# Attention score products issued in pairs of query blocks with a half-depth correction matmul, and the SBUF ring sizes re-balanced to pay for it

A Trainium2 kernel in Tile, reviewed for correctness before it was run.

## The reference

~~~python
import jax, jax.numpy as jnp
from jax import lax
import numpy as np
D_MODEL = 1024
BATCH = 1
SEQ = 2048
DEPTH = 1
CHUNK = 64
N_META = 16
D_CONV = D_MODEL // 2
N_SB_HEADS = 8
SB_HEAD_DIM = 64
D_SB = N_SB_HEADS * SB_HEAD_DIM
D_MIX = D_CONV + D_SB
CONV_WIDTH = 31
Q_BLOCK = 128
D_IN_PROJ = 3 * D_CONV + 4 * D_SB
RMS_EPS = 1e-6
LN_EPS = 1e-5
kernel_name = "hymba_conformer_stickbreaking_trunk"
def rms_norm(x, g):
    xf = x.astype(jnp.float32)
    y = xf * lax.rsqrt(jnp.mean(xf * xf, axis=-1, keepdims=True) + RMS_EPS)
    return (y * g.astype(jnp.float32)).astype(x.dtype)
def layer_norm(x, g, b):
    xf = x.astype(jnp.float32)
    mu = jnp.mean(xf, axis=-1, keepdims=True)
    var = jnp.mean(jnp.square(xf - mu), axis=-1, keepdims=True)
    y = (xf - mu) * lax.rsqrt(var + LN_EPS)
    return (y * g.astype(jnp.float32) + b.astype(jnp.float32)).astype(x.dtype)
def causal_depthwise_conv(x, w, b):
    c = x.shape[-1]
    y = lax.conv_general_dilated(
        x, w.astype(x.dtype)[:, None, :],
        window_strides=(1,), padding=[(CONV_WIDTH - 1, 0)],
        dimension_numbers=("NWC", "WIO", "NWC"), feature_group_count=c)
    return y + b.astype(x.dtype)
def stick_breaking_attention(q, k, v):
    bsz, seq_len, n_heads, head_dim = q.shape
    lp = -(-seq_len // Q_BLOCK) * Q_BLOCK
    pad = ((0, 0), (0, lp - seq_len), (0, 0), (0, 0))
    q, k, v = (jnp.pad(t, pad).transpose(0, 2, 1, 3) for t in (q, k, v))
    n_blocks = lp // Q_BLOCK
    q_blocks = q.reshape(bsz, n_heads, n_blocks, Q_BLOCK, head_dim).transpose(2, 0, 1, 3, 4)
    key_pos = jnp.arange(lp)
    scale = head_dim ** -0.5
    def one_block(args):
        q_blk, blk = args
        z = jnp.einsum("bhqd,bhkd->bhqk", q_blk, k).astype(jnp.float32) * scale
        q_pos = blk * Q_BLOCK + jnp.arange(Q_BLOCK)
        visible = key_pos[None, :] < q_pos[:, None]
        log_stay = jnp.where(visible, jax.nn.log_sigmoid(-z), 0.0)
        tail = lax.cumsum(log_stay, axis=3, reverse=True) - log_stay
        a = jnp.where(visible, jnp.exp(jax.nn.log_sigmoid(z) + tail), 0.0)
        return jnp.einsum("bhqk,bhkd->bhqd", a.astype(v.dtype), v)
    out = lax.map(one_block, (q_blocks, jnp.arange(n_blocks)))
    out = out.transpose(1, 0, 3, 2, 4).reshape(bsz, lp, n_heads, head_dim)
    return out[:, :seq_len]
def hybrid_layer(h, pre_g, post_g, w_in, conv_w, conv_b, conv_ln_g, conv_ln_b, w_pw2, b_pw2, w_out):
    bsz, seq_len, _ = h.shape
    u = rms_norm(h, pre_g)
    proj = u @ w_in.astype(u.dtype)
    glu_a, glu_b, conv_gate, q, k, v, sb_gate = jnp.split(
        proj, np.cumsum([D_CONV, D_CONV, D_CONV, D_SB, D_SB, D_SB]).tolist(), axis=-1)
    c = glu_a * jax.nn.sigmoid(glu_b)
    c = causal_depthwise_conv(c, conv_w, conv_b)
    c = jax.nn.silu(layer_norm(c, conv_ln_g, conv_ln_b))
    c = c @ w_pw2.astype(c.dtype) + b_pw2.astype(c.dtype)
    c = c * jax.nn.silu(conv_gate)
    heads = lambda t: t.reshape(bsz, seq_len, N_SB_HEADS, SB_HEAD_DIM)
    s = stick_breaking_attention(heads(q), heads(k), heads(v)).reshape(bsz, seq_len, D_SB)
    s = s * jax.nn.silu(sb_gate)
    mixed = jnp.concatenate([c, s], axis=-1) @ w_out.astype(h.dtype)
    return h + rms_norm(mixed, post_g)
def setup_inputs(seed: int = 0) -> dict:
    key = jax.random.key(seed)
    ks = jax.random.split(key, 12)
    f32 = jnp.float32
    nrm = lambda k, shape, s: jax.random.normal(k, shape, f32) * s
    return {
        "x": nrm(ks[0], (BATCH, SEQ, D_MODEL), 1.0),
        "meta_tokens": nrm(ks[1], (N_META, D_MODEL), 1.0),
        "pre_norm_g": 1.0 + nrm(ks[2], (DEPTH, D_MODEL), 0.02),
        "post_norm_g": 1.0 + nrm(ks[3], (DEPTH, D_MODEL), 0.02),
        "w_in": nrm(ks[4], (DEPTH, D_MODEL, D_IN_PROJ), D_MODEL ** -0.5),
        "conv_w": nrm(ks[5], (DEPTH, CONV_WIDTH, D_CONV), CONV_WIDTH ** -0.5),
        "conv_b": nrm(ks[6], (DEPTH, D_CONV), 0.02),
        "conv_ln_g": 1.0 + nrm(ks[7], (DEPTH, D_CONV), 0.02),
        "conv_ln_b": nrm(ks[8], (DEPTH, D_CONV), 0.02),
        "w_pw2": nrm(ks[9], (DEPTH, D_CONV, D_CONV), D_CONV ** -0.5),
        "b_pw2": nrm(ks[10], (DEPTH, D_CONV), 0.02),
        "w_out": nrm(ks[11], (DEPTH, D_MIX, D_MODEL), D_MIX ** -0.5),
    }
def reference(x, meta_tokens, pre_norm_g, post_norm_g, w_in, conv_w, conv_b, conv_ln_g,
              conv_ln_b, w_pw2, b_pw2, w_out):
    bsz = x.shape[0]
    meta = jnp.broadcast_to(meta_tokens.astype(x.dtype)[None], (bsz, N_META, D_MODEL))
    h = jnp.concatenate([meta, x], axis=1)
    for l in range(DEPTH):
        h = hybrid_layer(h, pre_norm_g[l], post_norm_g[l], w_in[l], conv_w[l], conv_b[l],
                         conv_ln_g[l], conv_ln_b[l], w_pw2[l], b_pw2[l], w_out[l])
    return h[:, N_META:]
_drawn_inputs = setup_inputs
def setup_inputs(seed=0):
    import zlib
    import numpy as np
    out = dict(_drawn_inputs(seed))
    spreads = {}
    factors = {'post_norm_g': 4.248,
     'conv_b': 3.023,
     'conv_ln_g': 4.783,
     'conv_ln_b': 5.923,
     'b_pw2': 3.341}
    for name, (base, spread) in spreads.items():
        noise = np.random.default_rng([zlib.crc32(name.encode()), seed]).standard_normal(out[name].shape)
        drawn = base * np.exp(spread * noise) if base else spread * noise
        out[name] = __import__('jax').numpy.asarray(drawn.astype(out[name].dtype))
    for name, factor in factors.items():
        out[name] = (out[name] * factor).astype(out[name].dtype)
    return out
~~~

## The kernel before

This version passed the check below.

Parts that the change does not touch are left out, as marked.

~~~python
from collections import deque
from contextlib import ExitStack
import numpy as np
import concourse.bass as bass
import concourse.tile as tile
from concourse import mybir
from concourse._compat import with_exitstack
from concourse.masks import make_identity
F32 = mybir.dt.float32
F32R = mybir.dt.float32r
BF16 = mybir.dt.bfloat16
AF = mybir.ActivationFunctionType
ALU = mybir.AluOpType
PSUM = bass.MemoryType.PSUM
DRAM = bass.MemoryType.DRAM
P = 128
D = 1024
KD = D // P
SEQ = 2048
NM = 16
TC = 512
NCH = SEQ // TC
NTB = TC // P
CC = 512
NJ = CC // P
NH = 8
HD = 64
CW = 31
HIST = CW - 1
NPROJ = 3584
OC = 256
MS = NM + 1
SCALE = HD ** -0.5
EV, WB, RAWS, PR, EHL = 6, 4, 2, 9, 4
APART = (), (), (2, 3), (1, 2, 3)
LAGS, LEAD = 1.5, 0.2
TAP, APART_TAP = 0.67, 1.25
EARLY = 6
LAG = 3
WINDOW = 10.0
BANKS = {"mm": 2, "T": 4, "av": 1, "cv": 1}
G_A, G_B, G_CG, G_Q, G_K, G_V, G_SG = (4 * i for i in range(7))
def slab_keys():
    for g in range(NPROJ // P):
        for k in range(0, KD, 4):
            yield "w_in", g * P, P, k
    for j in range(NJ):
        yield "w_pw2", j * P, P, 0
    for n in range(0, D, OC):
        for k in range(0, KD, 2):
            yield "w_out", n, OC, k
SHARES = (29.8, 172.7), (73.1, 217.8), (116.0, 217.8), (160.4, 138.3)
def extent(ap):
    return ap.offset, ap.offset + sum((n - 1) * abs(d) for d, n in list(ap.ap)[1:])
class Clock:
    def __init__(self):
        self.ready, self.used, self.free, self.rings, self.bufs = {}, {}, {}, {}, {}
        self.dma = 0.0
        self.soon = []
    def writers(self, ap, before=None):
        return [e for e in self.soon if e.touches(e.outs, ap) and (not before or e.n < before)]
    def readers(self, ap):
        return [e for e in self.soon if e.touches(e.ins, ap)]
    def at(self, ap, before=None):
        late = self.writers(ap, before)
        if late:
            return max(e.at() for e in late) + 1.5
        parts = self.ready.get(ap.name)
        if not parts:
            return 0.0
        lo, hi = extent(ap)
        hit = [t for o, t in parts.items() if lo <= o <= hi]
        return max(hit or parts.values())
    def take(self, tag, bufs, name):
        ring = self.rings.setdefault(tag, deque())
        self.bufs[tag] = bufs
        if len(ring) == bufs:
            self.free[name] = self.used.get(ring.popleft(), 0.0)
        ring.append(name)
    def oldest(self, tag, bufs):
        ring = self.rings.get(tag, ())
        return ring[0] if len(ring) == bufs else None
    def next_free(self, tag, n=1):
        ring = self.rings.get(tag, ())
        late = [0.0]
        for name in list(ring)[: max(0, n - (self.bufs.get(tag, n) - len(ring)))]:
            late.append(self.used.get(name, 0.0))
            late += [e.at() + 1.5 for e in self.soon if name in e.names]
        return max(late)
class Later:
    count = 0
    def __init__(self, clock, what, ins, outs, engine, date, room):
        self.clock, self.what, self.ins, self.outs = clock, what, ins, outs
        self.engine, self.date, self.room = engine, date, room
        Later.count += 1
# ... lines 96 to 98 left out
    def touches(mine, ap):
        for m in mine:
            if isinstance(m, str) or isinstance(ap, str):
                if m == ap:
                    return True
            elif m.name == ap.name:
                (a, b), (c, d) = extent(m), extent(ap)
                if a <= d and c <= b:
                    return True
        return False
    def at(self):
        t = max([self.date] + [self.clock.at(a, self.n) for a in self.ins])
        if self.room:
            t = max(t, self.clock.next_free(self.room))
        return t
class Engine:
    def __init__(self, clock, engine, cost, wait, run):
        self.clock, self.engine, self.cost, self.wait, self.run = clock, engine, cost, wait, run
        self.now = self.work = 0.0
        self.gap = None
    def __getattr__(self, name):
        call = getattr(self.engine, name)
        def issue(out, *args, **kw):
            c = self.clock
            outs = [out] + [kw[k] for k in ("accum_out",) if k in kw]
            ins = [a for a in (*args, *kw.values()) if hasattr(a, "ap")]
# ... lines 125 to 130 left out
            near = [a for a in ins if a.space != DRAM]
            when = max([c.at(a) for a in near] + [c.free.get(out.name, 0.0)]) + self.wait
            if self.gap:
                self.gap(when)
            n = max(int(np.prod(a.shape[1:])) for a in (out, *args) if hasattr(a, "shape"))
            busy, late = self.cost(name, n, kw)
            start = max(self.now, when)
            self.now = start + busy
            self.work += busy
            done = self.now + late
            if name == "dma_start":
                size = 4 * int(np.prod(out.shape))
                c.dma = max(c.dma, start + 1.6) + size / 370e3
                done = c.dma + 0.7
            for a in outs:
                c.ready.setdefault(a.name, {})[a.offset] = done
            for a in (*outs, *near):
                c.used[a.name] = max(c.used.get(a.name, 0.0), done)
            return call(out, *args, **kw)
        return issue
def pe_cost(name, n, kw):
    return max(4.5e-3 + n * 4.41e-4, 0.108 if n >= 64 else 0.06), 0.19
def dve_cost(name, n, kw):
    if "scan" in name:
# ... lines 155 to 167 left out
class Stream:
    def __init__(self, pieces, engine):
        self.pieces, self.engine, self.done = pieces, engine, 0.0
        self.need = next(pieces, None)
    def at(self):
        return self.need() if self.need else float("inf")
    def go(self):
        before = self.engine.work
        self.need = next(self.pieces, None)
        self.done += self.engine.work - before
@with_exitstack
def trunk(ctx: ExitStack, tc: tile.TileContext, x, meta, cpack, post_g, wpack, out):
    nc = tc.nc
    w_in, w_pw2, w_out = "w_in", "w_pw2", "w_out"
    clock = Clock()
    soon = clock.soon
    def run(e):
        if e in soon:
            soon.remove(e)
            e.what()
    def force(mark):
        for e in clock.writers(mark):
            run(e)
    def when(what, ins, outs=(), engine=None, date=0.0, tag=None):
        soon.append(Later(clock, what, ins, outs, engine, date, tag))
    pe = Engine(clock, nc.tensor, pe_cost, 0.15, run)
    dve = Engine(clock, nc.vector, dve_cost, 0.04, run)
    act = Engine(clock, nc.scalar, act_cost, 0.04, run)
    pool = Engine(clock, nc.gpsimd, pool_cost, 0.04, run)
    sp = Engine(clock, nc.sync, sp_cost, 0.0, run)
    def in_us(t, what, ins=(), outs=()):
        when(what, ins, outs, date=pe.now + t)
    slab_at = {key: wpack[i] for i, key in enumerate(slab_keys())}
    const = ctx.enter_context(tc.tile_pool(name="const", bufs=1))
    sb = ctx.enter_context(tc.tile_pool(name="sb", bufs=1))
    ps = ctx.enter_context(tc.tile_pool(name="ps", bufs=1, space=PSUM))
    dr = ctx.enter_context(tc.tile_pool(name="dr", bufs=1, space=DRAM))
    hold = set()
    def room(tag, bufs):
        while True:
            old = clock.oldest(tag, bufs)
            assert old not in hold, old
            late = [e for e in soon if old in e.names]
            if not late:
                return
            run(late[0])
    def T(tag, shape, bufs, dt=F32):
        room(tag, bufs)
        t = sb.tile(shape, dt, tag=tag, name=tag, bufs=bufs)
        clock.take(tag, bufs, t.name)
        return t
    def PT(tag, shape):
        bufs = BANKS[tag]
        room(tag, bufs)
        t = ps.tile(shape, F32, tag=tag, name=tag, bufs=bufs)
        clock.take(tag, bufs, t.name)
        return t
    def need(*aps, tag=None, given=None, evs=0):
        def at():
            if given and not given():
                return 1e6
            t = max([clock.at(a) for a in aps] + [0.0])
            if tag:
                t = max(t, clock.next_free(tag))
            if evs:
                t = max(t, clock.next_free("ev", evs) - 1.0)
            return t + 0.1
        return at
    ident = const.tile([P, P], F32, name="ident")
    make_identity(nc, ident)
    cp = const.tile([P, NJ * CW + KD + 4 * NJ], F32, name="cp")
    cw = cp[:, 0 : NJ * CW].rearrange("p (j w) -> p j w", w=CW)
    o = NJ * CW
    preg = cp[:, o : o + KD]
    o += KD
    convb = cp[:, o : o + NJ]
    lng = cp[:, o + NJ : o + 2 * NJ]
    lnb = cp[:, o + 2 * NJ : o + 3 * NJ]
    bpw = cp[:, o + 3 * NJ : o + 4 * NJ]
    nhalf = const.tile([P, 1], F32, name="nhalf")
    nc.gpsimd.memset(nhalf, -0.5)
    tri = const.tile([P, TC], F32, name="tri")
    nc.gpsimd.memset(tri, 0.0)
    one = nc.gpsimd.to_reg(1.0)
    nc.gpsimd.affine_select(
        tri[:, TC - P :], tri[:, TC - P :], pattern=[[-1, P]], compare_op=ALU.is_gt, fill=one,
        base=0, channel_multiplier=1,
    )
    vcol = [const.tile([P, NJ, NTB], F32, name=f"vcol{i}") for i in range(2)]
    zcol = const.tile([P, 1], F32, name="zcol")
    nc.gpsimd.memset(zcol, 0.0)
    vm = const.tile([P, 2, NJ, P], F32R, name="vm")
    km = const.tile([P, 2, NJ, 2 * NM], F32R, name="km")
    zt = const.tile([P, TC], F32, name="zt")
    cm = const.tile([P, NTB, NH, MS], F32, name="cm")
    sgm = const.tile([P, NTB, NH, MS], F32, name="sgm")
    ct = [const.tile([P, HIST + TC], F32, name=f"ct{j}") for j in range(NJ)]
    def clear():
        for j in range(NJ):
            nc.gpsimd.memset(ct[j][:, 0 : HIST - NM], 0.0)
        nc.gpsimd.memset(km.bitcast(F32), 0.0)
        nc.gpsimd.memset(vm.bitcast(F32), 0.0)
        nc.gpsimd.memset(cm, 0.0)
        nc.gpsimd.memset(sgm, 0.0)
    kscr = dr.tile([NH, 2, HD, NM + SEQ], F32, name="kscr")
    qscr = dr.tile([NJ, 2, P, NM + SEQ], F32, name="qscr")
    vscr = dr.tile([NJ, NM + SEQ, 2 * P], F32, name="vscr")
    sscr = dr.tile([NCH, NJ, P, TC], F32, name="sscr")
    gscr = dr.tile([NCH, NJ, P, TC], F32, name="gscr")
# ... lines 277 to 300 left out
    dve.gap = fill_gap
    def rstd_of(acc, n, eps, rows=P, cols=1):
        v = T("st1", [P, cols], 4)
        pool.tensor_scalar(v[:rows], acc[:rows], 1.0 / n, eps, op0=ALU.mult, op1=ALU.add)
        r = T("st2", [P, cols], 8)
        pool.tensor_tensor(
            r[:rows], v[:rows], nhalf[:rows].to_broadcast([rows, cols]), op=ALU.pow
        )
        return r
    def ev():
        return T("ev", [P, 1 + NM + TC], EV)[:, : NM + TC]
    def sumsq(t, rows=P):
        junk = T("ev", [P, D], EV, BF16)
        acc = T("st0", [P, 1], 4)
        act.activation(junk[:rows], t, AF.Square, accum_out=acc[:rows])
        return acc
    def split(y, hi, lo, eng=pool, then=None):
# ... lines 318 to 325 left out
    def finish_off(pieces):
        while True:
            try:
                next(pieces)
# ... lines 330 to 363 left out
    wscr = dr.tile([len(again), P, 2, 4 * P], F32, name="wscr")
    place = {key: wscr[i] for i, key in enumerate(again)}
    order = []
    there = set()
# ... lines 368 to 377 left out
    whole = [key for key, n, kept, save in order if not kept]
    at = {key: i for i, key in enumerate(slab_keys())}
    todo_raw = deque(zip(whole[::2], whole[1::2]))
    raws, ready, held, tags = deque(), deque(), [], deque()
    def load_raw():
        while todo_raw and len(raws) < RAWS:
            a, b = todo_raw.popleft()
            assert at[b] == at[a] + 1
            raw = T("wr", [P, 2, 4 * P], RAWS)
            sp.dma_start(raw, wpack[at[a] : at[a] + 2].rearrange("i p n -> p i n"))
            raws.append([raw, 0])
    def prepare(most=WB):
        while most and todo_w:
            if tags.count("w") < WB:
                tag, bufs = "w", WB
            elif not (raws or todo_raw) and tags.count("wr") < RAWS:
                tag, bufs = "wr", RAWS
            else:
                return
# ... lines 397 to 400 left out
            if kept:
                sp.dma_start(both.bitcast(F32), place[key][:, :, :n])
            else:
                if not raws:
# ... lines 405 to 422 left out
    def weights(w, n0, cols=P, ka=0, kb=KD):
# ... lines 424 to 431 left out
        return parts
    def mm3(w, mh, ml, nk, n, last=True, given=None):
        pt = None
        for k0 in range(0, nk, 2):
# ... lines 436 to 575 left out
    def in_proj(c):
        base = HIST - NM
        for j in range(NJ):
# ... lines 579 to 593 left out
            else:
                taps.append(conv(c, j))
        yield from qk_proj(c, G_K, kscr, True)
        yield from values(c)
        yield from qk_proj(c, G_Q, qscr, False)
    def values(c):
        for j in range(NJ):
            vts = []
            def ev_v(pt, o, n):
                if not vts:
                    vt = T("ev", [P, 1 + NM + TC], EV)
                    vts.append(vt)
                    if c == 0:
# ... lines 607 to 611 left out
                act.activation(vts[0][:, 1 + o : 1 + o + n], pt, AF.Copy)
            yield from proj(c, G_V + j, ev_v, True)
            def differences(vt, j):
                o = 0 if c == 0 else NM
                dv = T("ev", [P, 1 + NM + TC], EV)[:, : NM + TC]
                pool.tensor_tensor(
                    dv[:, o:], vt[:, o : NM + TC], vt[:, o + 1 :], op=ALU.subtract
# ... lines 619 to 621 left out
                if c == 0:
                    when(lambda: turn(dv, j, NM, 0, 1), [dv], ["v"], tag="T")
            def turn(dv, j, rows, t0, nb):
                pt = PT("T", [P, NTB, P])[:rows, :nb]
                for b in range(nb):
                    pe.transpose(pt[:, b], dv[:, t0 + b * rows : t0 + (b + 1) * rows], ident)
                for b in range(0, nb, 2):
                    n = min(2, nb - b)
                    part = T("mixs", [P, 2, 4, HD], 8, F32R)[:rows, 0:n]
                    hi, lo = part[:, :, 0::3, :], part[:, :, 1:3, :]
                    d = pt[:, b : b + n].rearrange("p b (h d) -> p b h d", d=HD)
                    act.activation(hi, d, AF.Copy)
                    dve.tensor_tensor(lo, d, hi.bitcast(F32), op=ALU.subtract)
                    row = c * TC + t0 + b * rows
                    when(
                        lambda row=row, n=n, part=part: sp.dma_start(
                            vscr[j, row : row + n * rows, :].rearrange(
                                "(b p) d -> p b d", p=rows
                            ),
                            part.rearrange("p b k d -> p b (k d)").bitcast(F32),
# ... lines 642 to 647 left out
    def meta_k():
        force("k")
        for e in range(2):
            rows = slice(e * HD, (e + 1) * HD)
            for i in range(2):
                sp.dma_start(
                    km[rows, i, :, e * NM : (e + 1) * NM].bitcast(F32),
                    kscr[e::2, i, :, 0:NM].rearrange("j d s -> d j s"),
                )
    def meta_v():
        force("v")
        for h in range(NH):
            e, j = h % 2, h // 2
            rows = slice(e * HD, (e + 1) * HD)
            for i in range(2):
                blk = (0 if i == 0 else 1) if e == 0 else (3 if i == 0 else 2)
                sp.dma_start(
                    vm[h * NM : (h + 1) * NM, i, j, rows].bitcast(F32),
                    vscr[j, 0:NM, blk * HD : (blk + 1) * HD],
                )
    def sb_gate(c):
        for j in range(NJ):
            def ev_g(pt, o, n):
                sg = ev()[:, :TC]
                act.activation(sg, pt, AF.Sigmoid)
                dve.tensor_tensor(sg, pt, sg, op=ALU.mult)
                when(lambda j=j: sp.dma_start(gscr[c, j], sg), [sg], ["g"])
            yield from proj(c, G_SG + j, ev_g, False)
    parts = []
    keep = {("z", -1): True}
    def conv(c, j):
        acc = T("acc", [P, TC], 4)
        run = PT("cv", [P, TC])
        dve.tensor_scalar(
            run, ct[j][:, 0:TC], cw[:, j, 0:1], convb[:, j : j + 1], op0=ALU.mult, op1=ALU.add
        )
        for w in range(1, CW):
            yield True
            dve.scalar_tensor_tensor(
                acc if w == CW - 1 else run,
# ... lines 688 to 690 left out
    def conv_apart(c, j):
# ... lines 692 to 700 left out
        for w in range(1, CW):
            yield True
            this, pd = pd, w + 1 < CW and product(w + 1)
            pool.tensor_tensor(acc, acc, this, op=ALU.add)
        accs[c][j] = acc
    def conv_norm(c, accs, sw, xh):
        scaled = []
        def summed():
            if len(accs) == NJ:
                return pe.now
            return max(dve.now, pool.now, pe.now) + 2.0 if taps or taps_apart else 1e6
        yield summed
        while taps:
# ... lines 714 to 722 left out
        for tb in range(NTB):
            yield need(*(accs[j][:, tb * P : (tb + 1) * P] for j in range(NJ)), tag="T")
            pt = PT("T", [P, CC])
            for j in range(NJ):
                pe.transpose(
# ... lines 728 to 734 left out
            when(lambda tb=tb, mv=mv: scale(tb, mv), [mv])
        yield need(given=lambda: len(scaled) == NTB)
        for j in range(NJ):
            yield need(*xh, tag="T", evs=1)
            pt = PT("T", [P, TC])
            for tb in range(NTB):
                pe.transpose(
                    pt[:, tb * P : (tb + 1) * P], xh[tb][:, j * P : (j + 1) * P], ident
                )
            g, b = lng[:, j : j + 1], lnb[:, j : j + 1]
            sg, y = ev()[:, :TC], accs[j]
            act.activation(sg, pt, AF.Sigmoid, scale=g, bias=b)
            act.activation(y, pt, AF.Identity, scale=g, bias=b)
            hi = T("mixs", [P, TC], 8, F32R)
            lo = T("mixs", [P, TC], 8, F32R)
            def swish(y, sg, hi, lo):
                dve.tensor_tensor(y, y, sg, op=ALU.mult)
                split(y, hi, lo)
            when(lambda a=(y, sg, hi, lo): swish(*a), [y, sg], [hi, lo])
            sw.append((hi, lo))
    def conv_gate(c, gates):
        for j in range(NJ):
            def ev_g(pt, o, n):
                act.activation(gates[j], pt, AF.Sigmoid)
                dve.tensor_tensor(gates[j], pt, gates[j], op=ALU.mult)
            yield from proj(c, G_CG + j, ev_g, False)
        keep["gates", c] = True
    def conv_out(c, sw, gates, mixc):
        yield need(given=lambda: len(sw) == NJ)
        for j in range(NJ):
            w = weights(w_pw2, j * P, P, 0, NJ)
            pt = yield from mm3(w, lambda k: sw[k][0], lambda k: sw[k][1], NJ, TC)
            y = gates[j] if j < NJ - 1 else ev()[:, :TC]
            dve.scalar_tensor_tensor(
                y, pt, bpw[:, j : j + 1], gates[j], op0=ALU.add, op1=ALU.mult
            )
            hi = T("mixc", [P, TC], 8, F32R)
            lo = T("mixc", [P, TC], 8, F32R)
            split(y, hi, lo)
            mixc.append((hi, lo))
        keep["conv", c] = True
    def load_q(c, h):
        force("q")
        q2 = T("q2", [P, 2, TC], 2, F32R)
        rows = slice(h % 2 * HD, (h % 2 + 1) * HD)
        for half in range(2):
            sp.dma_start(
                q2[half * HD : (half + 1) * HD].bitcast(F32),
                qscr[h // 2, :, rows, NM + c * TC : NM + (c + 1) * TC].rearrange("i p s -> p i s"),
            )
        return dict(q2=q2, prev=[None] * NTB)
    def load_k(h, kc):
        force("k")
        s0 = NM + kc * TC
        kk = T("kk", [P, TC], 2, F32R)
        sp.dma_start(
            kk.bitcast(F32), kscr[h, :, :, s0 : s0 + TC].rearrange("l d s -> (l d) s")
        )
        return kk
    def load_first(c, force=False):
        if ("first", c) not in keep and (force or (("q", c) in keep and ("z", c - 1) in keep)):
            keep["first", c] = load_q(c, 0), load_k(0, c)
    def attention(c, mixs):
        heads = {}
        def load_v(h, kc):
            if kc == c:
                force("v")
            s0, e = NM + kc * TC, h % 2
            vk = T("vk", [P, NTB, P], 2, F32R)
            sp.dma_start(
                vk.bitcast(F32),
                vscr[h // 2, s0 : s0 + TC, e * P : (e + 1) * P].rearrange(
                    "(b p) d -> p b d", p=P
                ),
            )
            return vk
        def weigh(u, r):
            h, kc, diag, kk = u["h"], u["kc"], u["diag"], u["kk"]
            hd = heads[h]
            prev = hd["prev"]
            wd = P * (r + 1) if diag else TC
            wz = max(wd, 256)
            z = PT("T", [P, TC])
            for i in range(2):
                pe.matmul(
                    z[:, :wz], hd["q2"][:, i, r * P : (r + 1) * P], kk[:, :wz],
                    start=(i == 0), stop=(i == 1),
                )
            act.activation(z[:, :wd], z[:, :wd], AF.Sigmoid, scale=-SCALE)
            pr = T("pr", [P, TC], PR)
            dve.tensor_tensor_scan(
                pr[:, :wd][:, ::-1], z[:, :wd][:, ::-1],
                tri[:, TC - wd :][:, ::-1] if diag else zcol.to_broadcast([P, TC]),
                1.0 if diag else prev[r][:, 0:1],
                op0=ALU.mult, op1=ALU.max,
            )
            prev[r] = pr
            u["a"].append(pr)
            if kc == 0:
                when(
                    lambda: pool.tensor_copy(cm[:, r, h, NM : NM + 1], pr[:, 0:1]), [pr], [cm]
                )
        def flip(u, b):
            r0 = b if u["diag"] else 0
            pt = PT("T", [P, TC])
            for r in range(r0, NTB):
                pe.transpose(
                    pt[:, r * P : (r + 1) * P], u["a"][r][:, b * P : (b + 1) * P], ident
                )
            ah = T("ah", [P, TC], 3, F32R)
            act.activation(ah[:, r0 * P :], pt[:, r0 * P :], AF.Copy)
            al = T("al", [P, TC], 3, F32R)
            dve.tensor_tensor(
                al[:, r0 * P :], pt[:, r0 * P :], ah[:, r0 * P :].bitcast(F32), op=ALU.subtract
            )
            u["at"].append((ah, al))
        def gather(u, b):
            r0 = b if u["diag"] else 0
            ah, al = u["at"][b]
            if u["diag"] and b == 0:
                heads[u["h"]]["av"] = PT("av", [P, TC])
            av = heads[u["h"]]["av"]
            first = u["diag"] and b == 0
            last = u["kc"] == 0 and b == NTB - 1
            v = u["vk"][:, b, :]
            pe.matmul(av[:, r0 * P :], v, ah[:, r0 * P :], start=first, stop=False)
            pe.matmul(av[:, r0 * P :], v, al[:, r0 * P :], start=False, stop=last)
            if last:
                finish(u["h"])
        def needs_of(u, b):
            first = u["diag"] and b == 0
            late = c == NCH - 1 and u["h"] >= EARLY and u["kc"] == 0 and b == NTB - 1
            return need(
                *u["at"][b], u["vk"], tag="av" if first else None,
                evs=2 if u["kc"] == 0 and b == NTB - 1 and not late else 0,
                given=(lambda: "s" in keep) if late else None,
            )
        def finish(h):
            m = (h % 2) * HD
            l = HD - m
            av = heads[h]["av"]
            if c == NCH - 1 and h >= EARLY:
                tmp = keep["s"]
                act.activation(tmp[m : m + HD], av[l : l + HD], AF.Copy)
                dve.tensor_tensor(
                    tmp[m : m + HD], av[m : m + HD], tmp[m : m + HD], op=ALU.add
                )
            else:
                tmp, oth = (T("ev", [P, 1 + NM + TC], EV)[m : m + HD, :TC] for _ in range(2))
                act.activation(tmp, av[l : l + HD], AF.Copy)
                act.activation(oth, av[m : m + HD], AF.Copy)
                def total():
                    pool.tensor_tensor(tmp, tmp, oth, op=ALU.add)
                    pool.dma_start(sscr[c, h // 2, m : m + HD], tmp)
                    keep["total", c, h] = True
                when(total, [tmp, oth], [tmp, "s"])
            del heads[h]
        order = [(h, kc) for h in range(NH) for kc in range(c, -1, -1)]
        load_first(c, True)
        heads[0], kk = keep["first", c]
        done = None
        flips = deque()
        pend = []
        fin = None
        for i in range(len(order) + 1):
            u = None
            if i < len(order):
                h, kc = order[i]
                u = dict(h=h, kc=kc, diag=kc == c, kk=kk, a=[], at=[])
                if i + 1 < len(order):
                    if order[i + 1][0] != h:
                        heads[h + 1] = load_q(c, h + 1)
                    kk = load_k(*order[i + 1])
            for b in range(NTB if u else len(flips)):
                if b == 1 and not u and c == NCH - 1:
                    fin = meta_keys(c, EARLY, NH, mixs)
                    next(fin)
                if u:
                    yield need(heads[u["h"]]["q2"], u["kk"], tag="T")
                    weigh(u, b)
                if len(pend) >= LAG:
                    yield needs_of(*pend[0])
                    gather(*pend.pop(0))
                if u and b == NTB - 1:
                    u["vk"] = load_v(u["h"], u["kc"])
                if flips and (b or not u or flips[0][0] is not done):
                    f = flips.popleft()
                    yield need(*f[0]["a"], tag="T")
                    flip(*f)
                    pend.append(f)
            if u:
                flips.extend((u, b) for b in range(NTB))
            if i == len(order) - 1:
                keep["z", c] = True
                load_first(c + 1)
            if i == 1:
                force(zt)
                yield need(zt, tag="T")
                pt = PT("T", [P, NTB, NH, NM])
                for r in range(NTB):
                    pe.transpose(
                        pt[:, r].rearrange("p h s -> p (h s)"), zt[:, r * P : (r + 1) * P], ident
                    )
                dve.tensor_copy(sgm[:, :, :, 0:NM], pt)
                pool.memset(sgm[:, :, :, NM:], 0.0)
                if c == 0:
                    in_us(15.0, meta_v, outs=[vm])
            done = u
        for p in pend:
            yield needs_of(*p)
            gather(*p)
        if fin:
            yield from fin
    def meta_keys(c, h0, h1, mixs):
        hs = slice(h0, h1)
        part = h1 - h0 < NH
        if h0 == 0:
            yield need(
                given=lambda: all(("total", c, h) in keep for h in range(h1))
                and (c < NCH - 1 or ("conv", c) in keep)
            )
        force("v")
        bm = ev()[:, :TC].rearrange("p (b h s) -> p b h s", b=NTB, h=NH)
        hold.add(bm.name)
        if part:
# ... lines 960 to 962 left out
        for r in range(NTB):
            fl = lambda t: t[:, r, hs].rearrange("p h s -> p (h s)")[:, ::-1]
            dve.tensor_tensor_scan(
                fl(sgm), fl(sgm), fl(cm), 0.0, op0=ALU.mult, op1=ALU.max
            )
        when(lambda: pool.tensor_copy(bm[:, :, hs], zm), [sgm], [bm])
        given = {}
        force("s")
        force("g")
        def bring(j):
            sp.dma_start(given[j][1], sscr[c, j])
            sp.dma_start(given[j][0], gscr[c, j])
            when(lambda: rest(j), [given[j][1], vcol[c % 2]], [given[j][1]])
        def rest(j):
            sr = given[j][1]
            s4 = sr.rearrange("p (b t) -> p b t", t=P)
            pool.tensor_tensor(
                s4, s4, vcol[c % 2][:, j].unsqueeze(2).to_broadcast([P, NTB, P]), op=ALU.add
            )
        def fetch(j):
            given[j] = [ev()[:, :TC] for _ in range(2)]
            hold.update(t.name for t in given[j])
            bring(j)
        js = range(h0 // 2, h1 // 2)
        if not part:
            both = [tok().rearrange("p j (i t) -> p j i t", i=2) for _ in range(2)]
            for j in js:
                given[j] = [both[j // 2][:, j % 2, i] for i in range(2)]
                in_us(0.8 * j, lambda j=j: bring(j), outs=[given[j][1]])
        elif not h0:
            fetch(0)
        yield need(bm, tag="T")
        if part and h0:
            given[NJ - 1] = keep["gate"], keep["s"]
            rest(NJ - 1)
        hold.remove(bm.name)
        pt = PT("T", [P, TC])
        for r in range(NTB):
            pe.transpose(
                pt[:, r * P : (r + 1) * P], bm[:, r].rearrange("p h s -> p (h s)"), ident
            )
        if part:
            ah = T("ehl", [P, TC], EHL, F32R)
            al = T("ehl", [P, TC], EHL, F32R)
        else:
            ah = T("ah", [P, TC], 3, F32R)
# ... lines 1009 to 1011 left out
        for j in js:
            if j + 1 in js and j + 1 not in given:
                fetch(j + 1)
            gt, sr = given[j]
            yield need(ah, al, vm, sr, gt, tag="T")
            pj = PT("T", [P, TC])
            pe.matmul(pj, vm[:, 0, j, :], ah, start=True, stop=False)
            pe.matmul(pj, vm[:, 0, j, :], al, start=False, stop=False)
            pe.matmul(pj, vm[:, 1, j, :], ah, start=False, stop=True)
            hold.difference_update((sr.name, gt.name))
            dve.tensor_tensor(sr, pj, sr, op=ALU.add)
# ... lines 1023 to 1027 left out
            mixs.append((hi, lo))
    def out_products(w, mix, ks, half, whole=True):
        bank = None
        for i, k in enumerate(ks):
            wh, wl = (t[:, i % 2, :] for t in w[i // 2])
            if i % 2 == 0:
                nxt = [m for kk in ks[i : i + 2] for m in mix[kk]]
                yield need(wh, wl, *nxt, tag=None if bank is not None else "mm")
            if bank is None:
                bank = PT("mm", [P, 2, OC])
            for b in range(2):
                tb = 2 * half + b
                mh, ml = (t[:, tb * P : (tb + 1) * P] for t in mix[k])
                o = bank[:, b, :]
                pe.matmul(o, mh, wh, start=(i == 0 and b == 0), stop=False)
                pe.matmul(o, mh, wl, start=False, stop=False)
                pe.matmul(o, ml, wh, start=False, stop=(whole and i == len(ks) - 1 and b == 1))
            if half and (i % 2 or i == len(ks) - 1):
                release()
        return bank
    def out_part(y, c):
        yield need(given=lambda: len(mixs[c]) >= NJ - 1)
        mix = mixc[c] + mixs[c]
        for n in range(0, D, OC):
# ... lines 1052 to 1063 left out
    def out_last(y, mh, ml):
        def products(o, tb, wh, wl, start, stop):
            h, l = (t[:, tb * P : (tb + 1) * P] for t in (mh, ml))
            pe.matmul(o, h, wh, start=start, stop=False)
            pe.matmul(o, h, wl, start=False, stop=False)
            pe.matmul(o, l, wh, start=False, stop=stop)
        def square(src, acc):
            junk = T("ev", [P, TC], EV, BF16)[:, : src.shape[1]]
            act.activation(junk, src, AF.Square, accum_out=acc)
        pg = keep["pg"]
        edge = TC + OC
        def pair(i):
# ... lines 1076 to 1078 left out
            for b in range(2):
                o = PT("T", [P, TC])
                products(o, 2 * i + b, *w0, True, True)
                os[b].append(o)
                o = PT("T", [P, OC])
                products(o, 2 * i + b, *(t[:, 0:OC] for t in w1), True, True)
                os[b].append(o)
                if b == 0:
                    for e in range(2):
                        o = keep["o"][:, e]
                        products(o, 2 * i + e, *(t[:, OC:] for t in w1), False, e == 1)
                os[b].append(keep["o"][:, b])
            for b in range(2):
# ... lines 1092 to 1290 left out
def kernel(**inputs):
# ... lines 1292 to 1316 left out
    aps = {
        n: nc.dram_tensor(n, a.shape, F32, kind="ExternalInput").ap() for n, a in arrays.items()
    }
    out = nc.dram_tensor("out", (SEQ, D), F32, kind="ExternalOutput").ap()
# ... lines 1321 to 1325 left out
~~~

## The change

Each score tile used to take two full 128-row matmuls, one with the high and one with the low part of q against stacked high and low parts of k. The new code keeps the full matmul for the high part of q. It reduces the low part to a 64-row product with the high part of k, dropping the negligible low-by-low term. Two query blocks are handled together, so that one correction uses array rows 0-63 and the other rows 64-127, each into its own PSUM bank. A second copy of the high part of k goes to partitions 64-127 of a doubled `kk` tile, paid for by one `ev` and one `pr` buffer.

~~~diff
--- before.py
+++ after.py
@@ -30,9 +30,9 @@
 NPROJ = 3584
 OC = 256
 MS = NM + 1
 SCALE = HD ** -0.5
-EV, WB, RAWS, PR, EHL = 6, 4, 2, 9, 4
+EV, WB, RAWS, PR, EHL = 5, 4, 2, 8, 4
 APART = (), (), (2, 3), (1, 2, 3)
 LAGS, LEAD = 1.5, 0.2
 TAP, APART_TAP = 0.67, 1.25
 EARLY = 6
@@ -221,15 +221,15 @@
         room(tag, bufs)
         t = ps.tile(shape, F32, tag=tag, name=tag, bufs=bufs)
         clock.take(tag, bufs, t.name)
         return t
-    def need(*aps, tag=None, given=None, evs=0):
+    def need(*aps, tag=None, n=1, given=None, evs=0):
         def at():
             if given and not given():
                 return 1e6
             t = max([clock.at(a) for a in aps] + [0.0])
             if tag:
-                t = max(t, clock.next_free(tag))
+                t = max(t, clock.next_free(tag, n))
             if evs:
                 t = max(t, clock.next_free("ev", evs) - 1.0)
             return t + 0.1
         return at
@@ -785,12 +785,13 @@
         return dict(q2=q2, prev=[None] * NTB)
     def load_k(h, kc):
         force("k")
         s0 = NM + kc * TC
-        kk = T("kk", [P, TC], 2, F32R)
+        kk = T("kk", [P, 2, TC], 2, F32R)
         sp.dma_start(
-            kk.bitcast(F32), kscr[h, :, :, s0 : s0 + TC].rearrange("l d s -> (l d) s")
+            kk[:, 0].bitcast(F32), kscr[h, :, :, s0 : s0 + TC].rearrange("l d s -> (l d) s")
         )
+        sp.dma_start(kk[HD:, 1].bitcast(F32), kscr[h, 0, :, s0 : s0 + TC])
         return kk
     def load_first(c, force=False):
         if ("first", c) not in keep and (force or (("q", c) in keep and ("z", c - 1) in keep)):
             keep["first", c] = load_q(c, 0), load_k(0, c)
@@ -807,20 +808,31 @@
                     "(b p) d -> p b d", p=P
                 ),
             )
             return vk
-        def weigh(u, r):
-            h, kc, diag, kk = u["h"], u["kc"], u["diag"], u["kk"]
-            hd = heads[h]
-            prev = hd["prev"]
-            wd = P * (r + 1) if diag else TC
-            wz = max(wd, 256)
-            z = PT("T", [P, TC])
-            for i in range(2):
+        def scores(u, r0):
+            q2, kk = heads[u["h"]]["q2"], u["kk"]
+            out = []
+            for r in (r0, r0 + 1):
+                wd = P * (r + 1) if u["diag"] else TC
+                wz = max(wd, 256)
+                z = PT("T", [P, TC])
                 pe.matmul(
-                    z[:, :wz], hd["q2"][:, i, r * P : (r + 1) * P], kk[:, :wz],
-                    start=(i == 0), stop=(i == 1),
-                )
+                    z[:, :wz], q2[:, 0, r * P : (r + 1) * P], kk[:, 0, :wz],
+                    start=True, stop=False,
+                )
+                out.append((z, wd, wz))
+            for e, (z, wd, wz) in enumerate(out):
+                rows, r = slice(e * HD, (e + 1) * HD), r0 + e
+                pe.matmul(
+                    z[:, :wz], q2[rows, 1, r * P : (r + 1) * P], kk[rows, e, :wz],
+                    start=False, stop=True,
+                )
+            for e, (z, wd, wz) in enumerate(out):
+                weigh(u, r0 + e, z, wd)
+        def weigh(u, r, z, wd):
+            h, kc, diag = u["h"], u["kc"], u["diag"]
+            prev = heads[h]["prev"]
             act.activation(z[:, :wd], z[:, :wd], AF.Sigmoid, scale=-SCALE)
             pr = T("pr", [P, TC], PR)
             dve.tensor_tensor_scan(
                 pr[:, :wd][:, ::-1], z[:, :wd][:, ::-1],
@@ -909,10 +921,11 @@
                 if b == 1 and not u and c == NCH - 1:
                     fin = meta_keys(c, EARLY, NH, mixs)
                     next(fin)
                 if u:
-                    yield need(heads[u["h"]]["q2"], u["kk"], tag="T")
-                    weigh(u, b)
+                    if b % 2 == 0:
+                        yield need(heads[u["h"]]["q2"], u["kk"], tag="T", n=2)
+                        scores(u, b)
                 if len(pend) >= LAG:
                     yield needs_of(*pend[0])
                     gather(*pend.pop(0))
                 if u and b == NTB - 1:
~~~

## The check

The check is the build for the chip, then a run in the instruction-level simulator with its race detector on. The run must end, and the outputs must be finite and agree with the reference within bounds. The ways it can end:

A. it passes
B. a data race: two accesses to the same memory (SBUF, PSUM or DRAM) that nothing orders, a PSUM bank conflict among them
C. a semaphore race: a wait that different increments can meet, or an increment or clear that is not ordered with a wait and can change what the wait sees
D. deadlock or hang: instructions wait on each other for ever, whether the build finds the cycle, the simulator stops, or the run times out
E. NaN or inf turns up in an output or on the way
F. wrong values: finite, but they differ from the reference by more than the check allows
G. a read of memory that was never written or still holds another tile's data, or an access out of bounds
H. the build refuses the kernel: no space, an operand or instruction that the hardware rules do not allow, or a check of the builder such as low-precision accumulation
I. the chip stops the program with an error

## The review, before the run

**`pr` ring (least trusted).** Each unit makes four `pr` tiles. The guard `flips[0][0] is not done` leaves `flip(u_i, 3)` until step b=0 of unit i+2. For an off-diagonal unit that flip reads all four tiles of `u["a"]`.

- Before, one `weigh` preceded the flip: 4+4+1 = 9, exactly the old `PR`.
- Now `scores(u, 0)` traces two scans ahead of it: 4+4+2 = 10, against `PR` = 8.
- `room("pr", 8)` cannot help, because flips sit in a deque and not in `soon`.

Both scans therefore wait for transposes that come later in the code. This is a cycle only if those transposes need the scans.

- They read tiles of `u_i`, which are already written.
- Their `pt` needs a `T` slot. Without other streams, the four preceding `T` tiles are two flip tiles of unit i, traced in unit i+1, then z0 and z1. The flip tiles drain through `ah` and `al`, with no dependence on the new scans.
- z0 and z1 stay pinned until the flip, leaving two `T` slots for the flip and other streams. Tiles from `turn`, `conv_norm` or `meta_keys` traced in between drain independently of the new scans in the visible code.
- Tile hands out slots at first write and may run other ready work, so the flip can overtake the scans. The cost should be a stall.

At b=2 the next two scans reuse `u_i.a[2]` and `u_i.a[3]`, released by the same flip. In chunk 0 every unit is diagonal, so `flip(u, 3)` reads only `a[3]`; the first two slots are already free.

**`ev` ring, 6 to 5.** `room` asserts `old not in hold`. In the last chunk `meta_keys(c, 0, EARLY)` holds `bm` and two fetched tiles, then fetches two more, filling all five. `bm` leaves `hold` before the second fetch. Two foreign allocations between the first and second fetch would make the fourth fetched tile evict a held one. The late heads use `keep["s"]`, not `ev`, and conv must be finished. This looks safe, but hidden streams prevent closing it.

**PSUM.** z0 and z1 are separate one-bank `T` tiles. Each gets `start=True, stop=False` over `:wz`, then `start=False, stop=True` over the same columns. The interleaved start is in another bank, so it cannot clear the first group's written bits; the Trainium skill's "PSUM — Partial Sum Buffer" page limits the clear to one bank. `need(..., n=2)` matches the two allocations. The concurrent row tiles write different banks, so they do not collide.

**Row tiles.** Operands are `q2[rows, 1, ...]` and `kk[rows, e, :wz]`, both starting at partition 0 or 64, with output at partition 0. The skill's "TensorE: Matmul & The Clock Gate" page allows these row starts. No other K=64 matmul is visible, so a builder objection to float32r here has a small chance.

**Values.** `load_q` puts the high and low parts of q in both partition halves. The first matmul gives qhi·(khi+klo). For e=0, `kk[0:64, 0]` is khi; for e=1, `kk[64:128, 1]` is khi from `kscr[h, 0]`. Both add qlo·khi. The dropped qlo·klo is second order.

**Uninitialised bytes.** `kk[0:64, 1]` is never written and never read. With `wd`=128, `wz`=256, both matmuls cover the 128 columns that are read.

**Loads.** `kk` keeps two buffers; each is written by two DMAs into disjoint regions and read only by `scores`. Tile orders both DMAs against the matmuls and the reuse. The DMA shapes are [128, 512] and [64, 512].

**Space.** `kk` adds 2×2048 = 4096 bytes per partition. Dropping an `ev` (at least 2116) and a `pr` (2048) returns 4164.

**Python.** `weigh` now takes `z` and `wd`; its remaining body uses `h`, `kc`, `diag` and `prev`, all bound. `u["a"]` is appended in order r0, r0+1.

Chances: A 63%, B 3%, C 1%, D 17%, E 1%, F 3%, G 3%, H 8%, I 1%.

Forecast: A.

## The result

The version deadlocked.

~~~text
DeadlockException: Deadlock detected!
Tile pr_6925 (needed by I-6926, InstTensorScalarPtr from kernel.py::149) is waiting for a slot of tag 'pr' (without tag= or offset=, a tile's tag is its name) of pool 'sb' (bufs=8); all of that tag's slots are held by pr_6481, pr_6484, pr_6597, pr_6600, pr_6708, pr_6711, pr_6791, pr_6794.
If the tiles on a line above must be live at the same time, raise bufs= for their tag or give some of them another tag.
  line 1334, in kernel: with tile.TileContext(nc) as tc:
~~~

## The repair

A later version passed the same check. Against the failing version:

~~~diff
--- before.py
+++ after.py
@@ -915,32 +915,31 @@
                 u = dict(h=h, kc=kc, diag=kc == c, kk=kk, a=[], at=[])
                 if i + 1 < len(order):
                     if order[i + 1][0] != h:
                         heads[h + 1] = load_q(c, h + 1)
                     kk = load_k(*order[i + 1])
             for b in range(NTB if u else len(flips)):
                 if b == 1 and not u and c == NCH - 1:
                     fin = meta_keys(c, EARLY, NH, mixs)
                     next(fin)
-                if u:
-                    if b % 2 == 0:
-                        yield need(heads[u["h"]]["q2"], u["kk"], tag="T", n=2)
-                        scores(u, b)
                 if len(pend) >= LAG:
                     yield needs_of(*pend[0])
                     gather(*pend.pop(0))
                 if u and b == NTB - 1:
                     u["vk"] = load_v(u["h"], u["kc"])
                 if flips and (b or not u or flips[0][0] is not done):
                     f = flips.popleft()
                     yield need(*f[0]["a"], tag="T")
                     flip(*f)
                     pend.append(f)
+                if u and b % 2 == 0:
+                    yield need(heads[u["h"]]["q2"], u["kk"], tag="T", n=2)
+                    scores(u, b)
             if u:
                 flips.extend((u, b) for b in range(NTB))
             if i == len(order) - 1:
                 keep["z", c] = True
                 load_first(c + 1)
             if i == 1:
                 force(zt)
                 yield need(zt, tag="T")
                 pt = PT("T", [P, NTB, NH, NM])
~~~

## Which parts matter

Each of these was run through the same check:

- only the part of the repair at lines 924 to 927 (from `if u:`) of the failing version: was refused by the build ("IndexError: list index out of range /   line 1222, in merge: s.go() /   line 176, in go: self.need = next(self.pieces, None)")
- only the part of the repair at lines 938 to 938 (from `if u:`) of the failing version: deadlocked, as before

## Why

**Code order.** In the failing version each step of a unit runs, in this order, `scores(u, b)` on even `b`, at most one `gather`, and at most one `flip`. `flips` is extended only after a unit's four steps. At `b == 0` the guard `flips[0][0] is not done` lets through only a leftover flip of the unit before last. So unit i+1 traces `flip` 0, 1 and 2 of unit i, and `flip(u_i, 3)` falls at `b == 0` of unit i+2, after `scores(u, 0)` of that step.

**Slots.** Every unit makes four `pr` tiles. If unit i is off-diagonal, `r0` is 0 and `flip(u_i, 3)` reads all of `u["a"]`, so none of its four tiles can be released before that flip. When `scores(u_{i+2}, 0)` is traced, four tiles of unit i and four of unit i+1 are live, and two more are asked for: 4 + 4 + 2 = 10, against `PR` = 8. The old code traced one `weigh` there, 4 + 4 + 1 = 9, which was exactly its `PR`. The change raised the demand by one and cut the ring by one.

**Waiter and holder.** The waiter comes first in code: the scan in `weigh` that writes the new `pr`. The last readers of the oldest holders, the transposes of `flip(u_i, 3)`, come later. The earlier-coded scan therefore waits for a release that later-coded work must produce.

**The message fits.** The eight holders fall into four pairs whose numbers differ by 3, for example 6481 and 6484, as two successive `weigh` calls would give. The waiter, `pr_6925`, then opens a fifth pair. Four pairs are two whole units if the waiter is the first tile of a unit. That alignment is inferred, but the other one does not fit. At `b == 2`, the oldest holders would be `a[2]` and `a[3]` of unit i, whose last reader already stands earlier in the code. A diagonal unit i does not fit either, because its `a[0]` and `a[1]` are last read by flips 0 and 1, traced a unit earlier.

**The repair.** It moves the `scores` block behind the flip. At `b == 0`, `flip(u_i, 3)` now comes first, and no transpose reads a tile of unit i after it. The two scans then take two of those slots, and the pair at `b == 2` takes the other two. Eight slots are enough, with none to spare, and each new scan needs only releases whose readers precede it. This is a cure of the ordering. `PR`, `EV`, the paired matmuls and the doubled `kk` are unchanged and are not the fault by themselves.

**The partial runs.** Both parts of the repair are halves of one move.
- Deleting the early block alone leaves `u["a"]` empty, which accounts for the `IndexError` when `flip` indexes it.
- Adding the late block alone keeps the early call, and it deadlocked as before. It also doubles the `pr` tiles, so it does not isolate the order alone.

**Not settled.** Those transposes read tiles already written, so something else must have kept them from going ahead. The two score tiles, which the scans must read, hold two of the four `T` banks. Work of other streams traced at the `yield` before the flip could close the loop through `T`. The printed message names only `pr`, and much of the kernel is left out, so this link is not shown. Raising `PR` to 10 would also match the count. It is not run, and whether it fits in SBUF is not shown.

## On a chip

The build stops here, so no program exists that a chip could run. If this order were forced by hand, the Trainium skill's "TensorE: Matmul & The Clock Gate" page calls the VectorE queue strict FIFO, so a scan waiting for its slot would hold up all later VectorE work. Whether that ends in a hang depends on the link that is not shown.

## The review in hindsight

The review found the right place and the right numbers: "4+4+2 = 10, against `PR` = 8", with the freeing flip traced after the scans, and it named the `pr` ring as least trusted. It then chose A and gave D 17%.

The step that went wrong is "so the flip can overtake the scans. The cost should be a stall." It took permission to reorder as proof that the transposes would be reached. The review had itself counted that two of four `T` banks stay pinned, and for other streams' tiles in the remaining two it offered "drain independently of the new scans in the visible code", although the `yield` before the flip admits streams whose bodies are partly left out. That left the suspicion open, not closed.

The stronger hint was in the code. The old `PR` of 9 equalled the old live count exactly, so in the passing version no scan depended for its `pr` slot on a transpose written after it. The change created that dependence for two scans at once, and no line guaranteed that the transposes could go first.

## What to carry to other kernels

When a change batches producers or trims a ring, count the live tiles at the worst trip and check that the last reader of the slot being reused stands earlier in the code than the new writer. A writer that needs a release from later-coded work should be treated as a likely deadlock, and permission to reorder should not be taken as proof that the later work will be reached. Tracing the consumer before the producer can cure it without adding a buffer, as the repair here did.
